# A change to a kernel

A Trainium2 kernel in raw Bass. Each change is traced through the code before it is run; then its result is given, and at the end why.

## The inputs

From the reference program:

~~~python
D_MODEL = 1024
BATCH = 1
SEQ = 256
DEPTH = 2
N_HEADS_MLA = 8
MLA_QK_NOPE = 64
MLA_QK_ROPE = 32
MLA_V = 64
MLA_Q_RANK = 768
MLA_KV_RANK = 256
MLA_QK = MLA_QK_NOPE + MLA_QK_ROPE
N_HEADS_SB = 8
SB_HEAD = 64
N_HEADS_MOBA = 8
MOBA_HEAD = 64
MOBA_BLOCK = 256
MOBA_TOPK = 3
MOBA_Q_CHUNK = 32
Q_BLOCK = 128
ROPE_THETA = 500000.0
PARTIAL_ROPE_DIM = MOBA_HEAD // 4
D_FF = 4 * D_MODEL
N_BRANCH = 3
EPS = 1e-6
NEG_INF = -1e30
W_MLA = N_HEADS_MLA * MLA_V
W_SB = N_HEADS_SB * SB_HEAD
W_MOBA = N_HEADS_MOBA * MOBA_HEAD
IN_SPLITS = (MLA_Q_RANK, MLA_KV_RANK, MLA_QK_ROPE, 3 * W_SB, 3 * W_MOBA, N_BRANCH * D_MODEL)
D_IN = sum(IN_SPLITS)
SPLIT_POINTS = [int(v) for v in np.cumsum(IN_SPLITS)[:-1]]
N_A_LAYERS = DEPTH // 2
N_B_LAYERS = DEPTH - N_A_LAYERS
N_DENSE = (DEPTH + 1) // 2
N_MOE = DEPTH // 2
ROPE_THETA_2 = 10000.0
LN_EPS = 1e-5
DN_ALPHA = (2.0 * DEPTH) ** 0.25
DN_BETA = (8.0 * DEPTH) ** -0.25
RET_HEADS = 4
RET_DK = D_MODEL // RET_HEADS
NSA_HEADS = 16
def setup_inputs(seed=0):
    out = dict(first_inputs(seed))
    for name, value in second_inputs(seed + 1).items():
        if name != "x":
            out[name + "_2"] = value
    return out
def setup_inputs(seed=0):
    import zlib
    import numpy as np
    out = dict(_drawn_inputs(seed))
    spreads = {}
    factors = {'norm1_g': 3.93,
     'q_norm_g': 8.0,
     'kv_norm_g': 8.0,
     'ret_gn_g_2': 17.796,
     'cmp_k_pe_2': 8.0,
     'cmp_k_w1_2': 2.858,
     'cmp_v_pe_2': 3.748}
    for name, (base, spread) in spreads.items():
        noise = np.random.default_rng([zlib.crc32(name.encode()), seed]).standard_normal(out[name].shape)
        drawn = base * np.exp(spread * noise) if base else spread * noise
        out[name] = __import__('jax').numpy.asarray(drawn.astype(out[name].dtype))
    for name, factor in factors.items():
        out[name] = (out[name] * factor).astype(out[name].dtype)
    return out
~~~

## The kernel

This version passes the check below. Parts that the changes do not touch are left out, as marked.

~~~python
from contextlib import ExitStack
import numpy as np
import concourse.bass as bass
from concourse import mybir
F32 = mybir.dt.float32
F32R = mybir.dt.float32r
BF16 = mybir.dt.bfloat16
I32 = mybir.dt.int32
ALU = mybir.AluOpType
ACT = mybir.ActivationFunctionType
AX = mybir.AxisListType.X
P = 128
S = 256
NT = S // P
D = 1024
DEPTH = 2
RING = 4
LEAD = 3
EXPERT_RING = 12
UROWS = 2
UCOLS = 512
USIZE = UROWS * UCOLS
KB = D // P
HD = 64
NH = 8
# ... lines 26 to 35 left out
NSA_H, NSA_G = 16, 4
CMP_LEN, CMP_STRIDE, N_CMP, CMP_HID = 32, 16, 15, 256
# ... lines 38 to 40 left out
ATT_UNITS, FF_UNITS = 88, 64
SIDE = 24
def modulation_schedule():
    chunks, after = [(0, "b", i * 512, i * 512) for i in range(4)], [-1] * 16
    for l in range(DEPTH):
        base = l * (ATT_UNITS + FF_UNITS)
# ... lines 47 to 56 left out
MOD_CHUNKS, MOD_AFTER = modulation_schedule()
# ... lines 58 to 62 left out
def mods_through(unit):
    return sum(after <= unit for after in MOD_AFTER)
# ... lines 65 to 70 stand in the diff
                ("nsa_cos", 64), ("nsa_sin", 64), ("inv_mla", 16), ("inv_mb", 8), ("lower_index", 64), ("eps", 1), ("not_earlier", P), ("own_head", NH)]
CONST_AT, _n = {}, 0
# ... lines 73 to 110 left out
        self.weave, self.pending = {}, None
    def at(self, name, more=0):
        v = self.n.get(name, 0) + more
        for reg, stride in self.loops:
            if stride.get(name):
                v = reg * stride[name] + v
        return v
    def add(self, name, k=1):
        self.n[name] = self.n.get(name, 0) + k
# ... lines 120 to 141 left out
        unit = self.n["unit"] - 1
        pieces = self.weave.pop(unit, []) if not self.loops else []
# ... lines 144 to 146 left out
    def parity(self, name):
        assert all(s.get(name, 0) % 2 == 0 for _, s in self.loops)
        return self.n.get(name, 0) % 2
# ... lines 150 to 157 left out
    before, loops = dict(c.n), c.loops
# ... lines 159 to 171 left out
def program(nc, a, consts, decays, out):
    ctx = ExitStack()
    with ctx:
        def sb(name, shape, dt=F32):
            return ctx.enter_context(nc.sbuf_tensor(name, shape, dt))
        def sem(name):
            return ctx.enter_context(nc.semaphore(name))
# ... lines 179 to 183 left out
        work = sb("work", [P, NT, D])
        xh = sb("xh", [P, KB, S], F32R)
        xl = sb("xl", [P, KB, S], F32R)
# ... lines 187 to 189 left out
        mod_a = sb("mod_a", [P, 3 * D])
# ... lines 191 to 204 left out
        ps = ctx.enter_context(nc.psum_tensor("ps", [P, 8, 512], F32))
        with ExitStack() as attentions:
            proj = attentions.enter_context(nc.sbuf_tensor("proj", [P, NT, 2560], F32))
            qT = attentions.enter_context(nc.sbuf_tensor("qT", [P, NH, S], F32))
            kT = attentions.enter_context(nc.sbuf_tensor("kT", [P, NH, S], F32))
# ... lines 210 to 217 left out
        def k_(name):
            return const[:, CONST_AT[name][0]:CONST_AT[name][1]]
        ident = k_("ident")
# ... lines 221 to 224 left out
        unit_used = sem("unit_used")
        evac_act = sem("evac_act")
        evac_dve = sem("evac_dve")
# ... lines 228 to 231 left out
        job_act = sem("job_act")
        job_dve = sem("job_dve")
        src_ready = sem("src_ready")
        vec_ready = sem("vec_ready")
        act_ready = sem("act_ready")
# ... lines 237 to 245 left out
        bias_ready = [sem(f"bias_ready{i}") for i in range(4)]
# ... lines 247 to 252 stand in the diff
        positions_ready = sem("positions_ready")
# ... lines 254 to 260 left out
        gates = mod_b[:, 0:2 * D].rearrange("p (t n) -> p t n", t=NT)
# ... lines 262 to 283 left out
        CW = NSA_G * N_CMP
        kv_shift = [att[:, at:at + 1024].rearrange("p (g s) -> p g s", g=NSA_G) for at in (0, 2560)]
        flat = [att[:, at:at + 16 * CW].rearrange("p (b n) -> p b n", b=16) for at in (1024, 3584)]
        flat_h, flat_l = ([y[:, 4 * w:4 * w + 4, :].rearrange("p k s -> p (k s)")[:, 0:16 * CW]
                           .rearrange("p (b n) -> p b n", b=16) for w in range(2)] for y in (yh, yl))
        cmp_hid = [att[0:CW, at:at + CMP_HID] for at in (2048, 0)]
        cmp_hidT = att[:, 2304:2304 + 2 * CW].rearrange("p (b n) -> p b n", b=2)
        cmp_hid_heads = att[:, 2560:2560 + 2 * NSA_H * N_CMP].rearrange("p (b n) -> p b n", b=2)
        cmp_w2 = mod_a[:, 0:256].rearrange("p (w b n) -> p w b n", w=2, b=2)
        pe_col = mod_a[:, 256:288].rearrange("p (w b) -> p w b", w=2)
        router = mod_a[:, 512:576].rearrange("p (k n) -> p k n", k=KB)
        nsa_gate = mod_a[:, 1024:1120].rearrange("p (t n) -> p t n", t=NT)
        kc = mod_a[:, 1280:1280 + CW]
        cmp_p = mod_a[:, 1408:1408 + NT * NSA_H * N_CMP].rearrange("p (t h n) -> p t h n", t=NT, h=NSA_H)
        fac = mod_a[:, 2048:2112]
        cmp_w2_twice = mod_a[:, 576:832]
        key_twice = [att[:, at:at + 1024].rearrange("p (t n) -> p t n", t=NT) for at in (3072, 4096)]
        CH = NH * N_CMP
# ... lines 302 to 321 left out
        def pe_program(pe, c):
            def clear(e):
                e.wait_ge(t_lo, c.at("t", 2))
                e.wait_ge(job_act, c.at("job_a", 1))
                e.wait_ge(job_dve, c.at("job_d", 1))
            def chunks_read(e):
                e.wait_ge(evac_act, c.at("chunk", 2))
                e.wait_ge(evac_dve, c.at("chunk", 2))
            def source(e):
                c.add("src")
                e.wait_ge(src_ready, c.at("src"))
# ... lines 333 to 388 left out
            def side_job(e, fill):
                e.wait_ge(t_lo, c.at("t", 2))
                job(e, fill)
# ... lines 392 to 440 left out
                        def fill(e, bank):
                            for j in range(4):
                                at = (half * 4 + j) * P
                                tr = e.transpose(ps[:, bank, j * P:(j + 1) * P], side_p[g % 2][:, at:at + P], ident)
                            return tr
# ... lines 446 to 461 left out
                def piece(e):
                    source(e)
                    side_turn(e, lambda t, b: heads[:, t, b * P:(b + 1) * P], 4)
# ... lines 465 to 534 left out
                    def fill(e, bank):
                        for j in range(4):
                            at = (half * 4 + j) * P
                            tr = e.transpose(ps[:, bank, j * P:(j + 1) * P], own_p[i % 2][:, at:at + P], ident)
                        return tr
                    job(e, fill)
            def own_outputs(e, i):
# ... lines 542 to 547 left out
                for place_, h in enumerate(bank_order(n)):
                    head = s * NH + h0 + h
                    at = (3 + 2 * kind) * 256 + head // 4 * HD
                    for b in range(t + 1):
                        w = slice((place_ * (t + 1) + b) * P, (place_ * (t + 1) + b + 1) * P)
                        mm = e.matmul(ps[:, 4 + t, (h0 + h) * HD:(h0 + h + 1) * HD], own_pT[i % 2][:, w],
# ... lines 554 to 556 left out
            def cmp_scores(e):
                for t in range(NT):
                    for h in range(NSA_H):
                        rows_ = slice(h % 2 * HD, h % 2 * HD + HD)
                        at = (t * NH + h // 2) * N_CMP
                        mm = e.matmul(ps[:, 4 + h % 2, at:at + N_CMP], qT[rows_, h // 2, t * P:(t + 1) * P],
                                      kc[rows_, h // 4 * N_CMP:(h // 4 + 1) * N_CMP], start=True, stop=True)
                mm.then_inc(score_ready, 1)
            def cmp_outputs(e):
                source(e)
                for s in range(2):
                    def fill(e, bank):
                        for t in range(NT):
                            tr = e.transpose(ps[0:CH, bank, t * P:(t + 1) * P],
                                             cmp_p[:, t, s * NH:(s + 1) * NH, :].rearrange("p h n -> p (h n)"), ident)
                        return tr
                    job(e, fill)
                clear(e)
                for s in range(2):
# ... lines 576 to 585 stand in the diff
                                for t in range(NT):
                                    at = (g + j) * P
# ... lines 588 to 608 stand in the diff
                        own_turns(e, i - 1)
# ... lines 610 to 670 left out
                def at(w, *pieces):
                    c.weave.setdefault(base + SIDE + w, []).extend(pieces)
                def lat_turns(first):
                    def piece(e):
                        if first == 0:
                            source(e)
                        side_turn(e, lambda t, b: lat[:, t, (first + b) * P:(first + b + 1) * P], 4)
# ... lines 678 to 752 left out
            def retention(e):
                X, Y = (xh, xl, P), (yh, yl, P)
# ... lines 755 to 805 left out
            def swiglu_dense(e):
                turn_tiles(e, lambda t, b: x[:, t, b * P:(b + 1) * P], KB)
                turned(e)
# ... lines 809 to 866 stand in the diff
                turned(e)
                chunk(e, (yh, yl, P), NT, D)
                chunk(e, (yh, yl, P), NT, D)
            def experts(e):
# ... lines 871 to 874 left out
                def fill(e, bank):
                    n = 0
                    for b in range(KB):
                        for part, r in ((xh, router_h), (xh, router_l), (xl, router_h)):
                            mm = e.matmul(ps[0:N_EXP, bank, 0:S], r[:, b, :], part[:, b, :],
# ... lines 880 to 908 left out
                    def rows(t):
                        return lambda e: job(e, lambda e, bank: e.transpose(ps[:, bank, 0:P],
                                                                            onehot[b][:, t, :].bitcast(F32), ident))
# ... lines 912 to 978 left out
        def act_program(act, c):
# ... lines 980 to 1019 left out
            def copy_to(dst):
                return lambda e, b: e.activation(dst, ps[:, b, 0:dst.shape[-1]], ACT.Copy)
            def sigmoid_to(dst):
                def read(e, b):
                    e.activation(dst[:, 0, :], ps[:, b, :], ACT.Sigmoid)
                    return e.activation(dst[:, 1, :], ps[:, b + 1, :], ACT.Sigmoid)
# ... lines 1026 to 1048 left out
            def plain(dst, src):
                return lambda e, bank: e.activation(dst, src(bank), ACT.Copy)
            def vec(e):
                c.add("vec")
                e.wait_ge(vec_ready, c.at("vec"))
# ... lines 1054 to 1087 left out
            def stick_soft(g):
                def piece(e):
                    soft = stick_p[g]
                    c.add("score")
                    e.wait_ge(score_ready, c.at("score"))
                    e.activation(soft, scores_at, ACT.Abs, scale=0.125)
                    e.drain().then_inc(act_ready, 1)
                    e.activation(soft, soft, ACT.Exp, scale=-1.0)
                    e.drain()
                    e.activation(soft, soft, ACT.Ln, bias=1.0).then_inc(act_ready, 1)
                return piece
            def stick_exponential(g):
                def piece(e):
                    c.add("score")
                    vec(e)
# ... lines 1103 to 1112 stand in the diff
                    vec(e)
                    sc = ps[:, 2 * (i % 2):2 * (i % 2) + 2, :].rearrange("p b n -> p (b n)")
                    for place_, h in enumerate(bank_order(n)):
                        span = slice(place_ * w, (place_ + 1) * w)
                        ex = e.activation(own_p[i % 2][:, span], sc[:, span], ACT.Exp, scale=0.125,
                                          bias=nmax[:, at + place_:at + place_ + 1], accum_out=rsum[:, at + h:at + h + 1])
                    ex.then_inc(own_prob, 1)
# ... lines 1120 to 1125 stand in the diff
                        jobs(e, own_prob_turns(plain, i - 1))
                c.add("score", NSA_STEPS)
            def activate(e, kind):
                wide, tiles = kind[0], kind[3]
                e.wait_ge(unit_used, c.at("unit", RING))
                for t in range(tiles):
                    r = e.activation(act_tmp[:, t, 0:wide], ps[:, t, 0:wide], ACT.Relu if kind is RELU2 else ACT.Silu)
                r.then_inc(evac_act, 1)
# ... lines 1134 to 1141 left out
            def mlp(e, hi, width, kind):
                steps, pair = width // kind[0], kind[2]
# ... lines 1144 to 1164 left out
                def at(w, *pieces):
                    c.weave.setdefault(base + SIDE + w, []).extend(pieces)
# ... lines 1167 to 1237 left out
            def retention(e):
# ... lines 1239 to 1248 left out
                for side in range(4):
                    def read(e, b):
                        e.activation(ret_V[:, 0, side * 512:side * 512 + 512], ps[:, b, :], ACT.Silu)
                        return e.activation(ret_V[:, 1, side * 512:side * 512 + 512], ps[:, b + 1, :], ACT.Silu)
                    chunk(e, D, read)
                root(e, 8)
                for half in range(2):
                    turn(e, yh, KB)
                    pass_units(e, 8)
                c.add("chunk")
# ... lines 1259 to 1286 stand in the diff
                chunk(e, D)
                root(e, 2)
            def shift_copy(w, g):
                def copy(e, bank):
                    src = ps[:, bank, :].rearrange("p (g s) -> p g s", g=2)
                    e.activation(kv_shift[w][0:HD, g:g + 2, :], src[0:HD], ACT.Copy)
                    return e.activation(kv_shift[w][HD:P, g:g + 2, 0:S - 1], src[HD:P, :, 1:S], ACT.Copy)
                return copy
            def experts(e):
                turn(e, xh, KB, by_tile=True)
                vec(e)
                e.activation(router_h, router, ACT.Copy).then_inc(act_ready, 1)
                vec(e)
                e.activation(xth, x[:, :, :], ACT.Copy).then_inc(act_ready, 1)
# ... lines 1301 to 1364 left out
        def own_head_turns(plain):
            return [plain(dst[:, h:h + 2, :], lambda bank: ps[:, bank, :].rearrange("p (h s) -> p h s", h=2))
# ... lines 1367 to 1372 stand in the diff
                       for s in range(2) for t in range(NT)])
        vec_ready_last, last_root = sem("vec_ready_last"), sem("last_root")
        def dve_program(dve, c):
            def split(e, ahead):
# ... lines 1377 to 1379 left out
                e.tensor_tensor(wlo[:, slot, :], src, whi[:, slot, :].bitcast(F32),
                                ALU.subtract).then_inc(split_lo, 1)
# ... lines 1382 to 1384 left out
            def add_modulation(e, m):
# ... lines 1386 to 1388 left out
                e.wait_ge(raw_ready[r % RING], r // RING * 16 + 16)
# ... lines 1390 to 1437 left out
            def copy_to(dst):
                return lambda e, b: e.tensor_copy(dst, ps[:, b + 1, 0:dst.shape[-1]])
# ... lines 1440 to 1465 left out
            def plain(dst, src):
                return lambda e, bank: e.tensor_copy(dst, src(bank))
            def to_act(e):
                e.drain().then_inc(vec_ready, 1)
            def from_act(e):
                c.add("act")
                e.wait_ge(act_ready, c.at("act"))
            def to_pe(e):
                e.drain().then_inc(src_ready, 1)
# ... lines 1475 to 1547 left out
                def piece(e):
                    c.add("score")
                    e.wait_ge(score_ready, c.at("score"))
                    from_act(e)
                    e.tensor_scalar(stick_lb, scores_at, 0.125, 0.0, ALU.mult, ALU.min)
# ... lines 1553 to 1567 left out
                def piece(e):
                    c.add("score")
                    e.wait_ge(score_ready, c.at("score"))
                    e.tensor_tensor(stick_lb, stick_lb, scores_at, ALU.add)
                    to_act(e)
# ... lines 1573 to 1615 left out
                def at(w, *pieces):
                    c.weave.setdefault(base + SIDE + w, []).extend(pieces)
# ... lines 1618 to 1631 left out
                    def piece(e):
                        rope_heads(e, proj[:, t, 1024:1056].rearrange("p (h d) -> p h d", h=1), 1, 16,
                                   cos_mla[:, t, :], sin_mla[:, t, :], 4608)
                        kt = k_cat[:, t, :].rearrange("p (h d) -> p h d", h=NH)
                        e.tensor_copy(kt[:, :, HD:MLA_QK], row_over_heads(proj[:, t, 1024:1056], NH))
# ... lines 1637 to 1838 left out
                def copy(dst):
                    return lambda e, b: e.tensor_copy(dst, ps[:, b + 1, :])
# ... lines 1841 to 1896 left out
            def act_copied(e):
                e.drain()
                e.wait_ge(job_act, c.at("job_a", 1))
            def shift_copy(w, g):
                def copy(e, bank):
                    src = ps[:, bank, :].rearrange("p (g s) -> p g s", g=2)
                    e.tensor_copy(kv_shift[w][0:HD, g:g + 2, :], src[0:HD])
# ... lines 1904 to 1964 stand in the diff
                        v = ps[0:CH, bank, s * HD:(s + 1) * HD].rearrange("p (o d) -> p o d", o=1).broadcast_to([CH, NH, HD])
# ... lines 1966 to 1978 stand in the diff
                for n in range(2):
                    def read(e, b):
                        w = slice(n * 512, (n + 1) * 512)
                        return e.scalar_tensor_tensor(x[:, :, w], x[:, :, w], ALPHA, ps[:, b:b + 2, :], ALU.mult, ALU.add)
                    chunk(e, D, read, [lambda e: half_moments(e, 0)] if n else ())
                layer_norm(e)
            def cmp_scores(e):
                c.add("score")
                e.wait_ge(score_ready, c.at("score"))
# ... lines 1988 to 2000 left out
            def cmp_weights(e):
# ... lines 2002 to 2015 left out
                e.drain()
# ... lines 2017 to 2025 stand in the diff
                    e.wait_ge(score_ready, c.at("score"))
# ... lines 2027 to 2032 left out
                def output(i):
# ... lines 2034 to 2046 left out
                    dst = work[:, t, s * 512:(s + 1) * 512].rearrange("p (h d) -> p h d", h=NH)
                    e.tensor_tensor(dst, dst, tmp, ALU.add)
                    e.drain()
                for i in range(NSA_STEPS + 3):
# ... lines 2051 to 2056 stand in the diff
                        act_copied(e)
                    if 0 < i <= NSA_STEPS:
                        jobs(e, own_prob_turns(plain, i - 1))
                    if i > 2 and (i - 3) % 3 != 1:
                        output(i - 3)
            def experts(e):
                turn(e, xh, xl, KB, by_tile=True)
                e.wait_ge(extra_small, 80)
# ... lines 2065 to 2249 left out
        def sp_program(sp, c):
# ... lines 2251 to 2280 left out
            def rows(w, at, blocks=UROWS):
                return w[bass.ds(at, blocks * P), :].rearrange("(j p) n -> p j n", p=P)
            def columns(e, w, n_rows, first, width=UCOLS):
                for i in range(units_of(n_rows)):
                    load(e, rows(w, i * UROWS * P)[:, :, bass.ds(first, width)])
# ... lines 2286 to 2359 left out
            sp.dma_start(const[:, :], consts).then_inc(const_ready, 16)
# ... lines 2361 to 2366 left out
            sp.dma_start(x[:, :, :], a["x"].rearrange("o (t p) n -> p (o t) n", p=P)).then_inc(x_ready, 16)
            for l in range(DEPTH):
                layer(sp, l)
            for part in range(3):
                loop(sp, c, 2, lambda e, i: [columns(e, a["ret_w_in_2"][0], D, i * D + (part * 2048 + side * 512))
                                             for side in range(2)])
            for kg in range(8):
# ... lines 2374 to 2386 stand in the diff
            sp.wait_ge(x_done, 1)
            sp.dma_start(out.rearrange("o (t p) n -> p (o t) n", p=P), x[:, :, :]).then_inc(stored, 16)
            sp.wait_ge(stored, 16)
        def pool_program(pool, c):
            def broadcast(v, n):
                return v.rearrange("(o n) -> o n", o=1).broadcast_to([P, n])
            def after(e, used, name):
                c.add(name)
                e.wait_ge(used, c.at(name))
                e.sem_inc(pool_tick, 1)
            pool.memset(zero[:, :], 0.0).then_inc(zero_ready, 1)
            for s, n in ((split_lo, RING), (unit_used, RING), (evac_act, 2), (evac_dve, 2), (t_lo, 2), (job_act, 1),
                         (job_dve, 1), (comb_free, 2), (gain_a_used, 1), (gain_b_used, 1), (bias_used[1], 1), (bias_used[2], 1)):
                pool.sem_inc(s, n)
# ... lines 2401 to 2443 left out
        extra_small = sem("extra_small")
# ... lines 2445 to 2478 left out
~~~

## The check

Each version is built for the chip and then run in the instruction-level simulator with its race detector on. The run must end, and the outputs must be finite and agree with the reference within bounds. A version can fail by a data race, a semaphore race, a deadlock, NaN or inf, wrong values, a read of memory that it has not written, or a refusal by the build. The simulator fills memory that was never written with NaN and refuses most reads of bytes that still belong to an earlier tile.

## Change 1, to the kernel above

~~~diff
--- before.py
+++ after.py
@@ -65,6 +65,10 @@
 def mods_after(unit):
     return range(mods_through(unit - 1), mods_through(unit))
 HEAD_GROUPS = [(0, 0, NH), (1, 0, NH // 2), (1, NH // 2, NH // 2)]
+NSA_UNITS = [(name, int(i)) for name, i in (u.split(".") for u in (
+    "kv0.0 kv0.1 kv0.2 kv0.3 q0.0 q0.1 q0.2 q0.3 q1.0 q1.1 v.0 v.1 q1.2 v.2 v.3 q1.3 v.4 v.5 kv1.0 v.6 v.7 kv1.1 k.0 k.1 "
+    "kv1.2 k.2 k.3 kv1.3 k.4 kv2.0 k.5 kv2.1 kv2.2 kv2.3 k.6 k.7 gates.0 gates.1 gates.2 gates.3").split())]
+NSA_COLUMNS = {"kv0": 0, "kv1": 512, "kv2": 1024, "q0": 1536, "q1": 2048, "gates": None}
 TWO_PI = 2.0 * np.pi
 CONST_WIDTHS = [("ident", P), ("later", P), ("ones", P), ("earlier", P), ("causal", 2 * P), ("iota", P),
                 ("cmp_mask", 2 * N_CMP), ("cmp_valid", 2 * N_CMP), ("ret_cos", 2 * P), ("ret_sin", 2 * P),
@@ -247,6 +251,7 @@
         bias_used = [sem(f"bias_used{i}") for i in range(4)]
         mod_used, mod_summed = sem("mod_used"), sem("mod_summed")
         key_ready = sem("key_ready")
+        hid_ready = sem("hid_ready")
         out_hi, out_lo = sem("out_hi"), sem("out_lo")
         pool_tick, pe_tick, dve_tick = sem("pool_tick"), sem("pe_tick"), sem("dve_tick")
         const_ready, x_ready, c_ready = sem("const_ready"), sem("x_ready"), sem("c_ready")
@@ -576,10 +581,9 @@
                     for t in range(NT):
                         job(e, lambda e, bank: e.matmul(ps[:, bank, :], cmp_pT[s][:, t * P:(t + 1) * P], cmp_v[s],
                                                         start=True, stop=True))
-            def own_attention(e):
-                source(e)
-                clear(e)
-                for kind in range(2):
+            def own_key_turns(kind):
+                def piece(e):
+                    source(e)
                     for g in range(0, NSA_G, 2):
                         def fill(e, bank):
                             for j in range(2):
@@ -588,21 +592,31 @@
                                     tr = e.transpose(ps[:, bank, (j * NT + t) * P:(j * NT + t + 1) * P],
                                                      key_twice[kind][:, t, at:at + P], ident)
                             return tr
-                        job(e, fill)
-                for pair in range(0, NH, 2):
-                    def fill(e, bank):
-                        for j in range(2):
-                            for t in range(NT):
-                                at = 1536 + (pair + j) * P
-                                tr = e.transpose(ps[:, bank, (j * NT + t) * P:(j * NT + t + 1) * P],
-                                                 proj[:, t, at:at + P], ident)
-                        return tr
-                    job(e, fill)
-                clear(e)
-                cmp_scores(e)
+                        side_job(e, fill)
+                return piece
+            def own_query_turns(first):
+                def piece(e):
+                    source(e)
+                    for pair in range(first, first + 4, 2):
+                        def fill(e, bank):
+                            for j in range(2):
+                                for t in range(NT):
+                                    at = 1536 + (pair + j) * P
+                                    tr = e.transpose(ps[:, bank, (j * NT + t) * P:(j * NT + t + 1) * P],
+                                                     proj[:, t, at:at + P], ident)
+                            return tr
+                        side_job(e, fill)
+                return piece
+            def own_attention(e):
+                chunks_read(e)
+                e.wait_ge(job_act, c.at("job_a"))
+                e.wait_ge(job_dve, c.at("job_d"))
                 for i in range(NSA_STEPS + 2):
                     if i < NSA_STEPS:
                         own_scores(e, i)
+                    if i == 0:
+                        clear(e)
+                        cmp_scores(e)
                     if i == 2:
                         cmp_outputs(e)
                     if 0 < i <= NSA_STEPS:
@@ -809,58 +823,77 @@
                 mlp(e, (xh, xl, P), (yh, yl, P), D_FF2, SWIGLU)
                 c.add("chunk")
             def sparse_attention(e):
-                turn_tiles(e, lambda t, b: x[:, t, b * P:(b + 1) * P], KB)
+                base, X = c.n.get("unit", 0), (xh, xl, P)
+                def src(t, b):
+                    return x[:, t, b * P:(b + 1) * P]
+                def at(i, *pieces):
+                    c.weave.setdefault(base + i, []).extend(pieces)
+                def block_turns(w):
+                    def piece(e):
+                        if w:
+                            c.add("key", NT)
+                            e.wait_ge(key_ready, c.at("key"))
+                        else:
+                            source(e)
+                        for g in range(0, NSA_G, 2):
+                            def fill(e, bank):
+                                for j in range(2):
+                                    for t in range(NT):
+                                        at = w * 512 + (g + j) * P
+                                        tr = e.transpose(ps[:, bank, (j * NT + t) * P:(j * NT + t + 1) * P],
+                                                         work[:, t, at:at + P], ident)
+                                return tr
+                            side_job(e, fill)
+                    return piece
+                def hidden_turns(e):
+                    for w in range(2):
+                        def fill(e, bank):
+                            for b in range(2):
+                                tr = e.transpose(ps[:, bank, b * CW:(b + 1) * CW], cmp_hid[w][:, b * P:(b + 1) * P],
+                                                 ident[0:CW, 0:CW])
+                            return tr
+                        e.wait_ge(hid_ready, NT)
+                        side_job(e, fill)
+                def cmp_heads(e):
+                    def keys(e, bank):
+                        for b in range(2):
+                            mm = e.matmul(ps[:, bank, 0:CW], cmp_w2_twice[:, b * P:(b + 1) * P], cmp_hidT[:, b, :],
+                                          start=b == 0, stop=b == 1)
+                        return mm
+                    def values(e, bank):
+                        for s in range(2):
+                            for b in range(2):
+                                mm = e.matmul(ps[0:CH, bank, s * HD:(s + 1) * HD], cmp_hid_heads[:, b, s * CH:(s + 1) * CH],
+                                              cmp_w2[:, 1, b, :], start=b == 0, stop=b == 1)
+                        return mm
+                    e.wait_ge(job_act, c.at("job_a", 1))
+                    e.wait_ge(job_dve, c.at("job_d", 1))
+                    job(e, keys)
+                    job(e, values)
+                at(5, block_turns(1))
+                at(6, block_turns(0))
+                at(12, source)
+                at(17, own_query_turns(0))
+                at(23, own_query_turns(4))
+                at(32, own_key_turns(0))
+                at(37, own_key_turns(1), hidden_turns)
+                at(39, cmp_heads)
+                turn_tiles(e, src, KB)
                 turned(e)
-                for _ in range(2):
-                    chunk(e, (xh, xl, P), NT, D)
-                chunk(e, (xh, xl, P), NT, D, 48)
-                for _ in range(3):
-                    chunk(e, (xh, xl, P), NT, D)
-                for w in range(2):
-                    source(e)
-                    clear(e)
-                    for g in range(0, NSA_G, 2):
-                        def fill(e, bank):
-                            for j in range(2):
-                                for t in range(NT):
-                                    at = w * 512 + (g + j) * P
-                                    tr = e.transpose(ps[:, bank, (j * NT + t) * P:(j * NT + t + 1) * P],
-                                                     work[:, t, at:at + P], ident)
-                            return tr
-                        job(e, fill)
-                for w in range(2):
-                    source(e)
-                    side = c.parity("chunk")
-                    e.wait_ge(evac_act, c.at("chunk", 1))
-                    e.wait_ge(evac_dve, c.at("chunk", 1))
-                    for i in range(16 // UROWS):
-                        unit(e, (flat_h[w], flat_l[w], CW), 1, i * UROWS, (2 * side,), CMP_HID, i == 0,
-                             i == 16 // UROWS - 1)
-                    c.add("chunk")
-                chunks_read(e)
-                clear(e)
-                for w in range(2):
-                    def fill(e, bank):
-                        for b in range(2):
-                            tr = e.transpose(ps[:, bank, b * CW:(b + 1) * CW], cmp_hid[w][:, b * P:(b + 1) * P],
-                                             ident[0:CW, 0:CW])
-                        return tr
-                    job(e, fill)
-                clear(e)
-                def keys(e, bank):
-                    for b in range(2):
-                        mm = e.matmul(ps[:, bank, 0:CW], cmp_w2_twice[:, b * P:(b + 1) * P], cmp_hidT[:, b, :],
-                                      start=b == 0, stop=b == 1)
-                    return mm
-                def values(e, bank):
-                    for s in range(2):
-                        for b in range(2):
-                            mm = e.matmul(ps[0:CH, bank, s * HD:(s + 1) * HD], cmp_hid_heads[:, b, s * CH:(s + 1) * CH],
-                                          cmp_w2[:, 1, b, :], start=b == 0, stop=b == 1)
-                    return mm
-                job(e, keys)
-                job(e, values)
-                clear(e)
+                for name, i in NSA_UNITS:
+                    if name in ("v", "k"):
+                        w = int(name == "v")
+                        if name == "v" and i == 0:
+                            source(e)
+                        unit(e, (flat_h[w], flat_l[w], CW), 1, i * UROWS, (4 + w,), CMP_HID, i == 0, i == 7)
+                        continue
+                    if i == 0:
+                        side = c.parity("chunk")
+                        e.wait_ge(evac_act, c.at("chunk", 1))
+                        e.wait_ge(evac_dve, c.at("chunk", 1))
+                    unit(e, X, NT, i * UROWS, (2 * side, 2 * side + 1), 48 if name == "gates" else UCOLS, i == 0, i == 3)
+                    if i == 3:
+                        c.add("chunk")
                 own_attention(e)
                 source(e)
                 turn(e, lambda t, b: work[:, t, b * P:(b + 1) * P], KB)
@@ -1103,10 +1136,11 @@
                     e.activation(stick_p[g], stick_lb, ACT.Exp).then_inc(prob_ready, 1)
                 return piece
             def own_attention(e):
-                jobs(e, own_head_turns(plain))
-                c.add("score")
-                vec(e)
-                e.activation(cmp_p, cmp_p, ACT.Exp).then_inc(act_ready, 1)
+                jobs(e, cmp_heads(plain))
+                def cmp_exponentials():
+                    c.add("score")
+                    vec(e)
+                    e.activation(cmp_p, cmp_p, ACT.Exp).then_inc(act_ready, 1)
                 def exponentials(i):
                     s, kind, t, h0, n = NSA_GROUPS[i]
                     at, w = kind * 16 + t * NH + h0, P * (t + 1)
@@ -1120,6 +1154,8 @@
                 for i in range(NSA_STEPS + 1):
                     if i < NSA_STEPS:
                         exponentials(i)
+                    if i == 0:
+                        cmp_exponentials()
                     if i == 2:
                         jobs(e, cmp_jobs(plain))
                     if i > 0:
@@ -1259,28 +1295,56 @@
                 left_to_dve(e)
                 root(e, 2)
             def sparse_attention(e):
-                turn(e, xh, KB, by_tile=True)
-                for i in (3, 4):
-                    chunk(e, D, copy_to(proj[:, 0, i * 512:(i + 1) * 512]))
-                def gates(e, b):
+                base = c.n.get("unit", 0)
+                def at(i, *pieces):
+                    c.weave.setdefault(base + i, []).extend(pieces)
+                def twice_values(e):
+                    e.wait_ge(evac_dve, c.at("chunk", 2))
+                    for t in range(NT):
+                        src = proj[:, t, 256:512].rearrange("p (g r d) -> p g r d", g=NSA_G, r=1)
+                        e.activation(work[:, t, 512:1024].rearrange("p (g r d) -> p g r d", g=NSA_G, r=2),
+                                     src.broadcast_to([P, NSA_G, 2, HD]), ACT.Copy).then_inc(key_ready, 1)
+                def rounded(w):
+                    def piece(e):
+                        vec(e)
+                        e.activation(flat_h[w], flat[w], ACT.Copy).then_inc(act_ready, 1)
+                    return piece
+                def gelu(w):
+                    def piece(e):
+                        e.wait_ge(unit_used, c.at("unit", RING - 1))
+                        e.activation(cmp_hid[w], ps[0:CW, 4 + w, 0:CMP_HID], ACT.Gelu_apprx_tanh).then_inc(hid_ready, 1)
+                    return piece
+                def heads(n):
+                    return lambda e: jobs(e, own_head_turns(plain)[n:n + 2])
+                def sigmoids(e, b):
                     e.activation(nsa_gate[:, 0, :], ps[:, b, 0:48], ACT.Sigmoid)
                     return e.activation(nsa_gate[:, 1, :], ps[:, b + 1, 0:48], ACT.Sigmoid)
-                chunk(e, D, gates)
-                for i in range(3):
-                    chunk(e, D, copy_to(proj[:, 0, i * 512:(i + 1) * 512]))
-                for w in range(2):
-                    jobs(e, [shift_copy(w, 0), shift_copy(w, 2)])
-                for w in range(2):
-                    vec(e)
-                    e.activation(flat_h[w], flat[w], ACT.Copy).then_inc(act_ready, 1)
-                for w in range(2):
+                at(4, twice_values)
+                at(6, lambda e: jobs(e, [shift_copy(1, 0), None]))
+                at(7, lambda e: jobs(e, [shift_copy(0, 0), None]))
+                at(8, rounded(1))
+                at(9, rounded(0))
+                at(18, heads(4))
+                at(21, gelu(1))
+                at(24, heads(6))
+                at(33, heads(0))
+                at(36, gelu(0))
+                at(38, heads(2), lambda e: jobs(e, hidden_heads(plain)))
+                turn(e, xh, KB, by_tile=True)
+                for name, i in NSA_UNITS:
+                    pass_units(e, 1)
+                    if name in ("v", "k") or i < 3:
+                        continue
                     side = c.parity("chunk")
-                    pass_units(e, 8)
                     c.add("chunk")
-                    e.wait_ge(unit_used, c.at("unit", RING))
-                    e.activation(cmp_hid[w], ps[0:CW, 2 * side, 0:CMP_HID], ACT.Gelu_apprx_tanh).then_inc(evac_act, 1)
-                jobs(e, [plain(cmp_hidT, lambda bank: ps[:, bank, 0:2 * CW].rearrange("p (b n) -> p b n", b=2)), None,
-                         plain(kc, lambda bank: ps[:, bank, 0:CW]), None])
+                    at_, through = NSA_COLUMNS[name], c.at("unit", RING)
+                    def evacuate(e, side=side, at_=at_, through=through):
+                        e.wait_ge(unit_used, through)
+                        read = sigmoids if at_ is None else copy_to(proj[:, 0, at_:at_ + 512])
+                        read(e, 2 * side).then_inc(evac_act, 1)
+                    c.pending = evacuate
+                c.pending(e)
+                c.pending = None
                 own_attention(e)
                 turn(e, yh, KB)
                 chunk(e, D)
@@ -1367,6 +1431,10 @@
                     for dst in (kT, qT) for h in range(0, NH, 2)]
         def own_prob_turns(plain, i):
             return [plain(own_pT[i % 2][:, half * 512:(half + 1) * 512], lambda bank: ps[:, bank, :]) for half in range(2)]
+        def hidden_heads(copy):
+            return [copy(cmp_hidT, lambda bank: ps[:, bank, 0:2 * CW].rearrange("p (b n) -> p b n", b=2)), None]
+        def cmp_heads(copy):
+            return [copy(kc, lambda bank: ps[:, bank, 0:CW]), None]
         def cmp_jobs(plain):
             return ([plain(cmp_pT[s], lambda bank: ps[0:CH, bank, 0:S]) for s in range(2)]
                     + [plain(work[:, t, s * 512:(s + 1) * 512], lambda bank: ps[:, bank, :])
@@ -1904,61 +1972,56 @@
                     return e.tensor_copy(kv_shift[w][HD:P, g:g + 2, 0:S - 1], src[HD:P, :, 1:S])
                 return copy
             def sparse_attention(e):
-                turn(e, xh, xl, KB, by_tile=True)
-                def rope_piece(t, at, heads, wait=False):
+                base = c.n.get("unit", 0)
+                def at(i, *pieces):
+                    c.weave.setdefault(base + i, []).extend(pieces)
+                def rope_heads_of_tiles(first, wait=False, tell=False):
                     def piece(e):
                         if wait:
                             chunks_read_by_act(e)
-                        cos, sin = (k_(n)[:, t * 32:(t + 1) * 32] for n in ("nsa_cos", "nsa_sin"))
-                        rope_heads(e, proj[:, t, at:at + heads * HD].rearrange("p (h d) -> p h d", h=heads), heads, 32,
-                                   cos, sin, 5120)
+                        src = proj[:, :, first:first + 256].rearrange("p t (h d) -> p t h d", h=4)
+                        shape = [P, NT, 4, 32]
+                        cos, sin = (k_(n).rearrange("p (t o d) -> p t o d", t=NT, o=1).broadcast_to(shape)
+                                    for n in ("nsa_cos", "nsa_sin"))
+                        t1, t2 = (mod_a[:, 2112 + i * 256:2368 + i * 256].rearrange("p (t h d) -> p t h d", t=NT, h=4)
+                                  for i in range(2))
+                        rope(e, src[:, :, :, 0:32], src[:, :, :, 32:64], cos, sin, t1, t2)
+                        if tell:
+                            to_pe(e)
                     return piece
-                for i in (3, 4):
-                    chunk(e, D, copy_to(proj[:, 1, i * 512:(i + 1) * 512]))
-                chunk(e, D)
-                for i in range(3):
-                    if i < 2:
-                        pieces = [rope_piece(i, 1536 + j * 256, 4, j == 0) for j in range(4)]
-                    else:
-                        pieces = [rope_piece(0, 0, 4, True), rope_piece(1, 0, 4), rope_piece(0, 512, 4), rope_piece(1, 512, 4)]
-                    chunk(e, D, copy_to(proj[:, 1, i * 512:(i + 1) * 512]), pieces)
-                e.wait_ge(extra_small, 80)
-                e.tensor_copy(cmp_w2_twice.rearrange("p (b r d) -> p b r d", b=2, r=2),
-                              cmp_w2[:, 0].rearrange("p b (r d) -> p b r d", r=1).broadcast_to([P, 2, 2, HD]))
-                def twice(kind, t):
+                def twice(dst, first):
                     def piece(e):
-                        at = (2 + 2 * kind) * 256
-                        src = proj[:, t, at:at + 256].rearrange("p (g r d) -> p g r d", g=NSA_G, r=1)
-                        e.tensor_copy(key_twice[kind][:, t, :].rearrange("p (g r d) -> p g r d", g=NSA_G, r=2),
-                                      src.broadcast_to([P, NSA_G, 2, HD]))
+                        for t in range(NT):
+                            src = proj[:, t, first:first + 256].rearrange("p (g r d) -> p g r d", g=NSA_G, r=1)
+                            e.tensor_copy(dst[:, t, 0:512].rearrange("p (g r d) -> p g r d", g=NSA_G, r=2),
+                                          src.broadcast_to([P, NSA_G, 2, HD]))
+                        to_pe(e)
                     return piece
-                for w in range(2):
-                    for t in range(NT):
-                        src = proj[:, t, w * 256:(w + 1) * 256].rearrange("p (g d) -> p g d", g=NSA_G)
-                        dst = work[:, t, w * 512:(w + 1) * 512].rearrange("p (g r d) -> p g r d", g=NSA_G, r=2)
-                        e.tensor_copy(dst[:, :, 0, :], src)
-                        e.tensor_copy(dst[:, :, 1, :], src)
-                    to_pe(e)
-                for w in range(2):
-                    jobs(e, [None, shift_copy(w, 2)])
-                act_copied(e)
-                for w in range(2):
-                    for b in range(16):
-                        src = kv_shift[w][:, :, 2 * b:2 * b + CMP_STRIDE * (N_CMP - 1) + 1:CMP_STRIDE]
-                        e.tensor_scalar(flat[w][:, b, :].rearrange("p (g n) -> p g n", g=NSA_G), src,
-                                        pe_col[:, w, b:b + 1], None, ALU.add)
-                    to_act(e)
-                    from_act(e)
-                    e.tensor_tensor(flat_l[w], flat[w], flat_h[w].bitcast(F32), ALU.subtract)
-                    to_pe(e)
-                pass_units(e, 8)
-                for w in range(2):
-                    if w:
-                        pass_units(e, 8, {0: [twice(0, 0)], 1: [rope_piece(0, 1024, 4, True)], 2: [twice(0, 1)],
-                                          3: [rope_piece(1, 1024, 4)], 5: [twice(1, 0)], 6: [twice(1, 1)]})
-                    c.add("chunk")
-                    e.wait_ge(evac_act, c.at("chunk", 2))
-                    e.sem_inc(evac_dve, 1)
+                def small_weights(e):
+                    e.wait_ge(extra_small, 80)
+                    e.tensor_copy(cmp_w2_twice.rearrange("p (b r d) -> p b r d", b=2, r=2),
+                                  cmp_w2[:, 0].rearrange("p b (r d) -> p b r d", r=1).broadcast_to([P, 2, 2, HD]))
+                def windows(w):
+                    def piece(e):
+                        act_copied(e)
+                        for b in range(2):
+                            first = b * CMP_STRIDE
+                            src = kv_shift[w][:, :, first:first + N_CMP * CMP_STRIDE]
+                            src = src.rearrange("p g (n b r) -> p b g n r", b=8, r=2)[:, :, :, :, 0]
+                            for g in range(NSA_G):
+                                e.tensor_tensor(flat[w][:, 8 * b:8 * b + 8, g * N_CMP:(g + 1) * N_CMP], src[:, :, g],
+                                                pe_col[:, w, 8 * b:8 * b + 8].rearrange("p (b o) -> p b o", o=1)
+                                                .broadcast_to([P, 8, N_CMP]), ALU.add)
+                        to_act(e)
+                    return piece
+                def remainder(w):
+                    def piece(e):
+                        from_act(e)
+                        e.tensor_tensor(flat_l[w], flat[w], flat_h[w].bitcast(F32), ALU.subtract)
+                        to_pe(e)
+                    return piece
+                def heads(n):
+                    return lambda e: jobs(e, own_head_turns(plain)[n:n + 2])
                 def values(e, bank):
                     own = const[0:CH, CONST_AT["own_head"][0]:CONST_AT["own_head"][1]]
                     for s in range(2):
@@ -1966,13 +2029,48 @@
                         r = e.tensor_tensor(cmp_v[s].rearrange("p (h d) -> p h d", h=NH), v,
                                             own.rearrange("p (h o) -> p h o", o=1).broadcast_to([CH, NH, HD]), ALU.mult)
                     return r
-                def hidden_heads(e, bank):
+                def value_heads(e, bank):
                     for b in range(2):
                         src = ps[:, bank, b * CW:(b + 1) * CW].rearrange("p (g o n) -> p g o n", g=NSA_G, o=1)
                         r = e.tensor_copy(cmp_hid_heads[:, b, :].rearrange("p (g o n) -> p g o n", g=NSA_G, o=4),
                                           src.broadcast_to([P, NSA_G, 4, N_CMP]))
                     return r
-                jobs(e, [None, hidden_heads, None, values])
+                at(4, rope_heads_of_tiles(0, True), twice(work, 0))
+                at(5, small_weights)
+                at(6, lambda e: jobs(e, [None, shift_copy(1, 2)]))
+                at(7, lambda e: jobs(e, [None, shift_copy(0, 2)]), windows(1))
+                at(8, windows(0))
+                at(9, remainder(1))
+                at(10, remainder(0))
+                at(12, rope_heads_of_tiles(1536, True))
+                at(15, rope_heads_of_tiles(1792, tell=True))
+                at(18, heads(4), rope_heads_of_tiles(2048, True))
+                at(21, rope_heads_of_tiles(2304, tell=True))
+                at(24, heads(6))
+                at(29, rope_heads_of_tiles(512, True))
+                at(30, twice(key_twice[0], 512))
+                at(33, heads(0))
+                at(34, rope_heads_of_tiles(1024, True))
+                at(35, twice(key_twice[1], 1024))
+                at(38, heads(2), lambda e: jobs(e, [None, value_heads]))
+                turn(e, xh, xl, KB, by_tile=True)
+                for name, i in NSA_UNITS:
+                    pass_units(e, 1)
+                    if name in ("v", "k") or i < 3:
+                        continue
+                    side = c.parity("chunk")
+                    c.add("chunk")
+                    at_, through = NSA_COLUMNS[name], c.at("unit", RING)
+                    def evacuate(e, side=side, at_=at_, through=through):
+                        if at_ is None:
+                            e.drain().then_inc(evac_dve, 1)
+                            return
+                        e.wait_ge(unit_used, through)
+                        copy_to(proj[:, 1, at_:at_ + 512])(e, 2 * side).then_inc(evac_dve, 1)
+                    c.pending = evacuate
+                c.pending(e)
+                c.pending = None
+                jobs(e, [None, values])
                 own_attention(e)
                 to_pe(e)
                 turn(e, yh, yl, KB)
@@ -2017,9 +2115,6 @@
                 e.tensor_tensor(whole, whole, over_heads(fac[:, 0:32], 32, N_CMP), ALU.mult)
                 to_pe(e)
             def own_attention(e):
-                to_pe(e)
-                jobs(e, own_head_turns(plain))
-                cmp_scores(e)
                 def greatest(i):
                     s, kind, t, h0, n = NSA_GROUPS[i]
                     c.add("score")
@@ -2051,6 +2146,8 @@
                     if i < NSA_STEPS:
                         greatest(i)
                     if i == 0:
+                        cmp_scores(e)
+                    if i == 1:
                         cmp_weights(e)
                     if i == 2:
                         jobs(e, cmp_jobs(plain))
@@ -2374,13 +2471,15 @@
                 for n in range(2):
                     load(sp, rows(a["ret_w_out_2"][0], kg * 256)[:, :, n * 512:(n + 1) * 512])
             mlp(sp, a["ffn_w_in_2"][0], a["ffn_w_out_2"][0], D_FF2, SWIGLU)
-            for i in range(2):
-                columns(sp, a["nsa_w_q_2"][0], D, i * 512)
-            columns(sp, a["nsa_w_q_2"][0], D, 1024, 48)
-            for i in range(3):
-                columns(sp, a["nsa_w_kv_2"], D, i * 512)
-            columns(sp, a["cmp_k_w1_2"], 2048, 0, CMP_HID)
-            columns(sp, a["cmp_v_w1_2"], 2048, 0, CMP_HID)
+            for name, i in NSA_UNITS:
+                if name in ("v", "k"):
+                    w, first, width = a[f"cmp_{name}_w1_2"], 0, CMP_HID
+                elif name[:2] == "kv":
+                    w, first, width = a["nsa_w_kv_2"], NSA_COLUMNS[name], UCOLS
+                else:
+                    w = a["nsa_w_q_2"][0]
+                    first, width = (1024, 48) if name == "gates" else (NSA_COLUMNS[name] - 1536, UCOLS)
+                load(sp, rows(w, i * UROWS * P)[:, :, first:first + width])
             for n in range(2):
                 columns(sp, a["nsa_w_out_2"][0], D, n * 512)
             experts(sp)
~~~

### Trace

1. Hunks in order.
- `NSA_UNITS` interleaves 40 weight units; `NSA_COLUMNS` maps them to `proj` columns.
- `hid_ready` is a new semaphore.
- PE: key and query transposes become woven `side_job` pieces. `own_attention` loses `source` and runs `cmp_scores` after `own_scores(0)`.
- PE `sparse_attention`: 12 woven pieces; the compression MLP moves to banks 4 and 5.
- ACT: `cmp_exponentials` follows `exponentials(0)`; new `twice_values`, `rounded`, `gelu`, head copies and pending evacuations.
- Job lists `hidden_heads` and `cmp_heads`, which ACT uses.
- DVE: ropes over both tiles, `twice`, `windows`, `remainder`, pending evacuations; `cmp_weights` moves to i=1.
- SP: loads follow `NSA_UNITS`.

2. Unit positions are kv0 0-3, q0 4-7, q1 8, 9, 12, 15, v 10, 11, 13, 14, 16, 17, 19, 20, kv1 18, 21, 24, 27, k 22, 23, 25, 26, 28, 30, 34, 35, kv2 29, 31, 32, 33, gates 36-39. The SP loop loads in this list's order. Query columns are `NSA_COLUMNS[name] - 1536`, so 0 and 512; gates use 1024 with width 48. The weight order agrees on all engines.

3. Can `gelu` read an unfinished bank? `gelu(1)` fires at 21, with the count at base+22. It waits for base+22+3, which, less the seed of 4, is base+21 units done: 0 through 20. v.7 is unit 20. `gelu(0)` at 36 covers units through 35, and k.7 is 35. The banks are `(4 + w,)` on both sides. `hid_ready` gets one increment from each, and PE waits for NT=2. This closes.

4. Do sources pair? DVE `to_pe` order is twice(work) at 4, remainder(1) at 9, remainder(0) at 10, ropes at 15 and 21, key twice at 30 and 35. PE sources are at 6, v.0 (10), 12, 17, 23, 32 and 37. That is seven and seven, in order; the k units start at 22, after the third. `cmp_weights` supplies the source of `cmp_outputs`.

5. Do jobs pair? PE issues two at 5 (w=1), 6 (w=0), 17 (qT 0-3), 23 (qT 4-7), 32 (kT 0-3), four at 37, and two at 39. ACT and DVE drain them at 6, 7, 18, 24, 33, 38 twice, and after the loop. `heads(4)` starts at the qT entries of `own_head_turns`. The pairing holds. `own_attention` waits for all but the last job of each engine; those last ones are `kc` and `cmp_v`, awaited by the later `clear`.

6. Is there a cycle before v.0? ACT 4 -> PE 5 -> ACT and DVE 6 -> DVE windows 7 -> ACT 8 -> DVE 9 -> PE 10. Each stage lies at or after its predecessor's unit and within the printed lead of 3. No cycle appears.

7. Do aliases in `att` collide? kv_shift[0] is 0-1024, flat[0] 1024-1984, cmp_hid[0] 2048-2304, cmp_hidT 2304-2424, kv_shift[1] 2560-3584, flat[1] 3584-4544, cmp_hid[1] 0-256. `gelu(1)` overwrites kv_shift[0] after PE unit 20, which follows `remainder(0)`. key_twice[0] at 3072 overlays flat[1] at 30, after DVE's own `from_act` for w=1. Rope temporaries in `mod_a` occupy 2112-2624, clear of `fac`, which ends at 2112.

8. The windows slice is first:first+240, and n*16+2b+r with r=0 peaks at 16+224+14=254. The upper half writes 0:255, so nothing unwritten is used. Each add is [P, 8, 15] with SBUF operands on VectorE, which is legal.

9. The reordered scores: DVE runs greatest(0), cmp_scores, greatest(1), cmp_weights; ACT runs exponentials(0), cmp_exponentials, exponentials(1). The `vec` signals pair in order. PE writes own banks 0-1 after `chunks_read`, and `cmp_scores` uses banks 4-5 after `clear`.

10. Who wrote what `twice_values` reads? It reads `proj[:, t, 256:512]` for both tiles. Tile 1 comes from DVE's kv0 evacuation, and `e.wait_ge(evac_dve, c.at("chunk", 2))` requires that evacuation (chunk n+1, plus the seed of 2). Tile 0 comes from ACT itself: the pending `copy_to(proj[:, 0, at_:at_ + 512])` with at_=0, stored after unit 3 and due before the piece at 4. It ends in `.then_inc(evac_act, 1)`.

11. Does anything order that ACT write before the ACT read of tile 0? The piece waits on `evac_dve` only. DVE's kv0 evacuation waits for `unit_used`, a PE count, and not for ACT. PE first needs kv0's `evac_act` at q1.0, unit 8, so no path returns through PE either. There is no `e.drain()` in the piece. The Trainium skill's PSUM page calls ScalarE's queue strict FIFO, which is issue order. The VectorE page measures a ScalarE accumulator output used by the next op as stale without a semaphore, and says that AWS's compiler treats a same-engine read-after-write as needing one. This kernel orders such reads: `stick_soft` puts a drain between dependent activations, and `act_copied` drains before DVE reads its own copies.

12. Could the driver close it? The remainder of the weave function, after `pieces = self.weave.pop(unit, [])`, is left out, and so is ACT's pass code. No printed line there drains. On DVE the matching piece goes through `chunks_read_by_act`, also left out. On ACT the piece names its only wait.

13. Other same-engine reads: `rounded` reads DVE data after `vec`. DVE `twice` reads rope results; the MLA piece likewise copies straight after `rope_heads`, but the closing lines of `rope` are left out. The gates reach DVE through `chunks_read` on PE and then `score_ready`.

14. Weighing: counts, columns, banks and aliases agree. One access without a printed order is ACT reading its own fresh `proj[:, 0, 256:512]` in `twice_values`. It occurs on every schedule at unit 4 and would be met before anything later. The forecast is a data race, with the reservation that an unprinted drain would close it.

Verdict before the run: it fails with a data race (chance of passing: 42 in 100).

### Result

The version failed with a data race.

~~~text
RaceCondition: Single-core race (core 0)
READ(proj) without proper synchronization with prior op WRITE(proj) which is Activation instruction #830, but this READ is only synchronized with Activation instructions through #829.
Prior Instruction I-15551 : ACT Activation wait:S[unit_used]>=442 out=[dt.float32@proj_set:[[5120, 128], [1, 512]]] in=[dt.float32@ps_set+1024:[[4096, 128], [1, 512]], 0, 1, 0] func=ActivationFunctionType.Copy  update:S[evac_act]++1
Current Instruction I-15553 : ACT Activation wait:S[evac_dve]>=100 out=[dt.float32@work_set+512:[[2048, 128], [1, 512]]] in=[dt.float32@proj_set+256:[[5120, 128], [64, 4], [0, 2], [1, 64]], 0, 1, 0] func=ActivationFunctionType.Copy  update:S[key_ready]++1
~~~

## Trying a fix

Steps 10 and 11 found this fault. Activation instruction #830 is the kv0 copy that writes columns 0:512 of `proj`; the `twice_values` read from column 256 waits only for `evac_dve` at 100, leaving it ordered through #829. A drain on ACT ahead of the tile loop supplies the missing order.

~~~diff
--- before.py
+++ after.py
@@ -1300,4 +1300,5 @@
                     c.weave.setdefault(base + i, []).extend(pieces)
                 def twice_values(e):
+                    e.drain()
                     e.wait_ge(evac_dve, c.at("chunk", 2))
                     for t in range(NT):
~~~

The drain completes the tile 0 copy before ACT reads it, as the drains in `stick_soft` do, and the existing `evac_dve` wait still covers tile 1. It changes no count and waits on no other engine, so it adds no cycle. The other printed dependent reads on ACT follow `vec` or a bank count. The remaining risk is a later fault in the woven pieces or the overlays of `att`, which this early stop may have hidden. Chance of passing: 70 in 100.

The patched version passed the check.

The run confirms that `e.drain()` cures the fault and that no later one stops this check; the patched version was not run on a chip. The drain waits for all of ACT's earlier work, not only for this copy. The wait `e.wait_ge(evac_act, c.at("chunk", 2))` is an untried alternative. The forecast's "follow `vec` or a bank count" is false: `stick_soft`'s dependent reads follow drains.

## Why change 1 failed

Issue order on one engine does not make a read after write safe: the VectorE page says that AWS's compiler treats it as needing a semaphore. The explicit drain in the patch serves too, because it waits for the engine to go fully idle. The page's ScalarE measurement is of an accumulator output used as the next `scale`, not of a wide copy, so harm on a chip here is unclear.

Before the change DVE made the doubled copies in `work`, so ACT did not reread its own `proj` columns there.

The trace in hindsight. The forecast was right, and by the real cause. Steps 10 and 11 decided it.

One count is false. Step 1 says "12 woven pieces"; the PE part weaves nine: two block turns, one bare `source`, two query turns, two key turns, `hidden_turns` and `cmp_heads`. Nothing later rests on it.

Step 12 left open whether an unprinted line of the weave or pass code drains. The message settles that none ordered this pair. Step 13 left the closing lines of `rope` open; the patched version keeps those reads and passes.

To carry over. When a copy is moved onto the engine that evacuated part of its source, check each half of the source by its writer: a wait on the other engine's semaphore does not cover the engine's own last write unless that signal is itself ordered after the write's completion. Otherwise the write needs a drain or a wait on its completion.
